# A change to a kernel

A Trainium2 kernel in Tile. Each change is traced through the code before it is run; then its result is given, and at the end why.

## The inputs

From the reference program:

~~~python
D_MODEL = 1024
BATCH = 1
SEQ = 256
DEPTH = 1
NSA_HEADS = 8
NSA_KV_GROUPS = 2
NSA_HEAD_DIM = 64
NSA_WIDTH = NSA_HEADS * NSA_HEAD_DIM
NSA_KV_WIDTH = NSA_KV_GROUPS * NSA_HEAD_DIM
CMP_LEN = 32
CMP_STRIDE = 16
CMP_HIDDEN = 256
SEL_BLOCK = 64
SEL_TOPN = 16
WINDOW = 512
Q_BLOCK = 128
ROPE_THETA = 500000.0
ROPE_DIM = NSA_HEAD_DIM // 4
RET_HEADS = 4
RET_QK_DIM = 128
RET_V_DIM = 256
RET_QK_WIDTH = RET_HEADS * RET_QK_DIM
RET_V_WIDTH = RET_HEADS * RET_V_DIM
RET_CHUNK = 128
RET_ROPE_BASE = 10000.0
RMS_EPS = 1e-6
GN_EPS = 1e-6
PROJ_SIZES = (
    NSA_WIDTH,
    NSA_KV_WIDTH,
    NSA_KV_WIDTH,
    NSA_KV_WIDTH,
    NSA_KV_WIDTH,
    NSA_KV_WIDTH,
    NSA_KV_WIDTH,
    NSA_HEADS * 3,
    NSA_WIDTH,
    RET_QK_WIDTH,
    RET_QK_WIDTH,
    RET_V_WIDTH,
    RET_V_WIDTH,
    D_MODEL,
    D_MODEL,
)
PROJ_TOTAL = sum(PROJ_SIZES)
N_MEM = 256
SSD_EXPAND = 2
D_INNER = SSD_EXPAND * D_MODEL
SSD_HEAD_DIM = 64
SSD_HEADS = D_INNER // SSD_HEAD_DIM
def setup_inputs(seed=0):
    out = dict(first_inputs(seed))
    for name, value in second_inputs(seed + 1).items():
        if name != "x":
            out[name + "_2"] = value
    return out
def setup_inputs(seed=0):
    import zlib
    import numpy as np
    out = dict(_drawn_inputs(seed))
    spreads = {}
    factors = {'b_nsa_gate': 3.271,
     'cmp_pe_k': 8.0,
     'cmp_pe_v': 6.053,
     'norm_mix_2': 2.699,
     'conv_b_2': 3.283,
     'ssd_norm_2': 3.26,
     'q_a_norm_2': 8.0,
     'kv_a_norm_2': 6.017,
     'norm_xattn_2': 8.0,
     'norm_mem_2': 8.0,
     'b_router_group_2': 29.56,
     'b_router_expert_2': 34.92,
     'norm_final_2': 7.885,
     'd_skip_2': 3.025,
     'norm_moe_2': 8.0}
    for name, (base, spread) in spreads.items():
        noise = np.random.default_rng([zlib.crc32(name.encode()), seed]).standard_normal(out[name].shape)
        drawn = base * np.exp(spread * noise) if base else spread * noise
        out[name] = jnp.asarray(drawn.astype(out[name].dtype))
    for name, factor in factors.items():
        out[name] = (out[name] * factor).astype(out[name].dtype)
    return out
~~~

## The kernel

This version passes the check below. Parts that the changes do not touch are left out, as marked.

~~~python
import math
from contextlib import ExitStack
import numpy as np
import concourse.bacc as bacc
import concourse.bass as bass
import concourse.tile as tile
from concourse import mybir
from concourse.bass_utils import run_bass_kernel_spmd
F32 = mybir.dt.float32
F32R = mybir.dt.float32r
I32 = mybir.dt.int32
AF = mybir.ActivationFunctionType
OP = mybir.AluOpType
AX = mybir.AxisListType
PSUM = bass.MemoryType.PSUM
# ... lines 16 to 21 stand in the diff
        self.at, self.parts, self.n = {}, [], 0
    def add(self, name, a):
        a = np.asarray(a)
        a = a.reshape(a.shape[0], -1)
        self.at[name] = (self.n, a.shape[1])
        self.n += a.shape[1]
        self.parts.append(a)
    def array(self):
        return np.ascontiguousarray(np.concatenate(self.parts, axis=1))
def constants():
    c = Packer()
    f = np.float32
    i = np.arange(P)
    c.add("tri", (i[:, None] <= i[None, :]).astype(f))
# ... lines 36 to 38 left out
    c.add("cm", np.concatenate([np.zeros((P, P), f), diag], axis=1))
# ... lines 40 to 43 left out
    pos = np.arange(256, dtype=f)
    ninv = (f(1.0) / (f(500000.0) ** (np.arange(0, 16, 2, dtype=f) / f(16)))).astype(f)
    nang = (pos[:, None] * ninv[None, :]).astype(f)
    rinv = (f(1.0) / (f(10000.0) ** np.linspace(0.0, 1.0, 64, dtype=f))).astype(f)
    rang = (pos[:, None] * rinv[None, :]).astype(f)
# ... lines 49 to 73 left out
def prepare(inp):
# ... lines 75 to 100 left out
    z, xbc, dt, qa, ckv, kr, gs, gm = (w[:, off[i]:off[i + 1]] for i in range(8))
# ... lines 102 to 118 left out
    w2 = [f[n].reshape(2, P, 64).transpose(1, 0, 2) for n in ("cmp_w2_k", "cmp_w2_v")]
# ... lines 120 to 127 left out
    wr = cat([g["w_router_group"], g["w_router_expert"]], axis=1)
# ... lines 129 to 140 left out
class K:
    def __init__(self, tc, t, at, dump=None):
        self.tc, self.nc, self.t, self.at = tc, tc.nc, t, at
        self.dump = dump or (lambda name, ap: None)
# ... lines 145 to 148 left out
    def sb(self, tag, shape, dt=F32):
        return self.pools[tag].tile(shape, dt, tag=tag, name=self.nm(tag))
    def ps(self, tag, shape):
        return self.pools[tag].tile(shape, F32, tag=tag, name=self.nm(tag))
    def c(self, name, which="cst"):
        o, n = self.at[which][name]
        return self.tiles[which][:, o:o + n]
    def piece(self, name, i, kc, n):
        nc = self.nc
        s = self.sb("w4", [P, kc, n])
        nc.sync.dma_start(out=s.rearrange("p k n -> p (k n)"), in_=self.t[name][i])
        h = self.sb("hl", [P, 2, kc, n], F32R)
        src = s.rearrange("p k n -> p (k n)")
# ... lines 162 to 168 left out
        mm(ps, l[0], r[0], start=first, stop=False)
        mm(ps, l[0], r[1], start=False, stop=False)
        mm(ps, l[1], r[0], start=False, stop=last)
    def tokmaj(self, name, i0, np_, kc, n, x, evac, tag="pa"):
        ps = [self.ps(tag, [P, 512])[:, :n] for _ in range(2)]
# ... lines 174 to 189 left out
        ps = [self.ps(tag, [P, 2, 256]) for _ in range(2)]
# ... lines 191 to 206 left out
        for _ in g:
            pass
    @staticmethod
    def weave(script, main):
        for s in script:
            if isinstance(s, int):
                for _ in range(s):
                    next(main, None)
            else:
                s()
# ... lines 217 to 224 left out
    def split(self, hi, lo, src, scale=None):
        nc = self.nc
        if scale is None:
            nc.scalar.activation(hi, src, AF.Copy)
            nc.vector.tensor_tensor(lo, src, hi.bitcast(F32), OP.subtract)
        else:
            nc.scalar.activation(hi, src, AF.Copy, scale=scale)
            nc.vector.scalar_tensor_tensor(lo, src, scale, hi.bitcast(F32), OP.mult, OP.subtract)
# ... lines 233 to 235 left out
    def rstd(self, ss, n):
        m = ss.shape[1]
        v = self.sb("sm", [P, 2, m])
        self.nc.vector.tensor_scalar(v[:, 0], ss, 1.0 / n, EPS, OP.mult, OP.add)
        self.nc.gpsimd.tensor_tensor(v[:, 1], v[:, 0], self.mhalf[:, :m], OP.pow)
        return v[:, 1]
    def sumsq(self, src, acc, junk):
        self.nc.scalar.activation(junk, src, AF.Square, accum_out=acc)
    def transposes(self, src, blocks, tag="pb"):
        ps = self.ps(tag, [P, len(blocks), 256])
# ... lines 246 to 249 left out
    def scaled(self, x):
        nc = self.nc
        xn = self.sb("a8", [P, 2, 1024])
        for t in range(2):
            ss = self.sb("sm", [P, 1])
# ... lines 255 to 258 left out
    def turns(self, h, xn, gain, tag="pb"):
# ... lines 260 to 266 left out
    def normed(self, x, gain):
        xn = self.scaled(x)
        h = self.sb("a16", [P, 2, 8, 256], F32R)
# ... lines 270 to 272 left out
    def rope(self, out, x, heads, half, cos, sin):
        nc = self.nc
        cb = cos[:, None, :].to_broadcast([P, heads, half])
        sb = sin[:, None, :].to_broadcast([P, heads, half])
        x1, x2 = x[:, :, 0:half], x[:, :, half:2 * half]
        t1 = self.sb("a2", [P, 2, heads, half])
        tt = nc.vector.tensor_tensor
# ... lines 280 to 285 left out
    def softmax(self, ps, n, keys, scale, mask, factor=None):
        nc = self.nc
        s = self.sb("a2", [P, n, keys])
        p = self.sb("a2", [P, n, keys])
# ... lines 290 to 302 left out
    def turned(self, p, t, pt):
        nc = self.nc
        if t == 0:
            tp = self.ps("pb", [P, 2, P])
            for b in range(2):
                nc.tensor.transpose(tp[:, b], p[:, b], self.ident)
            nc.scalar.activation(pt[:, :, 0:P], tp, AF.Copy)
        else:
            tp = self.ps("pb", [P, 2, 256])
            for b in range(2):
                for kt in range(2):
                    nc.tensor.transpose(tp[:, b, kt * P:(kt + 1) * P], p[:, b, kt * P:(kt + 1) * P], self.ident)
            nc.scalar.activation(pt[:, :, P:384], tp, AF.Copy)
    def run(self):
        self.pools, self.tiles = {}, {}
        with ExitStack() as outer:
            self.run_in(outer)
    def run_in(self, outer):
        tc, nc, t = self.tc, self.nc, self.t
        def pool(tag, bufs, ctx=outer, **kw):
            self.pools[tag] = ctx.enter_context(tc.tile_pool(name=tag, bufs=bufs, **kw))
        pool("one", 1)
        one = self.pools["one"]
        self.x0 = one.tile([P, 2, 1024], F32, tag="x0", name="x0")
        for i in range(2):
            nc.sync.dma_start(out=self.x0[:, i], in_=t["x"][:, i * 1024:(i + 1) * 1024])
        self.ident = one.tile([P, P], F32, tag="ident", name="ident")
        nc.scalar.dma_start(out=self.ident, in_=t["ident"])
        for which in ("vec", "cst"):
            n = t[which].shape[1]
            self.tiles[which] = one.tile([P, n], F32, tag=which, name=which)
            nc.scalar.dma_start(out=self.tiles[which], in_=t[which])
        n = t["row"].shape[1]
        self.tiles["row"] = one.tile([P, n], F32, tag="row", name="row")
        nc.scalar.dma_start(out=self.tiles["row"], in_=t["row"][0].partition_broadcast(P))
# ... lines 338 to 356 stand in the diff
        x = [self.x0[:, 0], self.x0[:, 1]]
        hh = self.normed(x, self.c("gpre", "vec"))
        h = self.chunks(hh)
        ncos, nsin = (self.c(n).rearrange("p (t d) -> p t d", t=2) for n in ("ncos", "nsin"))
        kcv = self.sb("a4", [P, 2, 512])
        def ev_k(t, ps):
            nc.scalar.activation(kcv[:, t], ps, AF.Copy)
            self.rope(kcv[:, t, 0:384].rearrange("p (g d) -> p g d", g=6), ps[:, 0:384].rearrange("p (g d) -> p g d", g=6),
                      6, 8, ncos[:, t], nsin[:, t])
        vsw = self.sb("a2", [P, 2, 256])
        gate = self.sb("a1", [P, 2, 24])
        def ev_v(t, ps):
            nc.scalar.activation(vsw[:, t], ps[:, 0:256], AF.Copy)
            nc.vector.tensor_tensor(gate[:, t], ps[:, 256:280], self.c("bgate", "row"), OP.add)
            nc.scalar.activation(gate[:, t], gate[:, t], AF.Tanh, scale=0.5)
            nc.vector.tensor_scalar(gate[:, t], gate[:, t], 0.5, 0.5, OP.mult, OP.add)
        qn = self.sb("a4", [P, 2, 512])
        def ev_q(t, ps):
            nc.scalar.activation(qn[:, t], ps, AF.Copy)
# ... lines 376 to 378 left out
        zn = self.sb("a4", [P, 4, 256])
        def ev_zn(j, ps):
            tz = self.sb("a2", [P, 2, 256])
            nc.scalar.activation(tz, ps, AF.Tanh, scale=0.5)
# ... lines 383 to 385 left out
        def ev_r(i):
            def ev(t, ps):
                if t == 0:
                    qk.append(self.sb("a4", [P, 2, 512]))
# ... lines 390 to 395 left out
                    s[key] = self.sb("a8", [P, 8, 256])
# ... lines 397 to 406 left out
                tz = self.sb("a2", [P, 512])
# ... lines 408 to 421 left out
        def late():
# ... lines 423 to 428 left out
        main = early()
# ... lines 430 to 433 left out
        onT = self.sb("a8", [P, 2, 4, 256], F32R)
# ... lines 435 to 438 left out
        main = late()
# ... lines 440 to 442 left out
        oR = self.sb("a16", [P, 2, 8, 256], F32R)
        og = s["og"]
        main = last()
# ... lines 446 to 458 left out
        npost = self.sb("a4", [P, 1024])
        nc.sync.dma_start(out=npost, in_=self.t["npost"][0].partition_broadcast(P))
        def ev_out(t, ps, xx):
            xn = xx[:, t]
            ss = self.sb("sm", [P, 2])
            for b in range(2):
                self.sumsq(ps[b], ss[:, b:b + 1], xn[:, 512 * b:512 * b + 512])
            s1 = self.sb("sm", [P, 1])
# ... lines 467 to 472 left out
        mem = self.sb("a8", [P, 2, 1024])
# ... lines 474 to 476 left out
            self.mh = self.sb("a16", [P, 2, 8, 256], F32R)
            for f in self.turns(self.mh, xm, self.c("norm_mem", "vec"), "pa"):
                f()
        acc = self.merge_out("wro", self.chunks(oR), 4, ta, tb, "wout", memory)
        xx = self.sb("a8", [P, 2, 1024])
# ... lines 482 to 484 left out
    def merge_out(self, wy, y, npc, ga, tb, wo, between=None):
        nc = self.nc
        mg = self.sb("a16", [P, 2, 8, 256], F32R)
        for nt in range(2):
            def ev(j, p, nt=nt):
                u = self.sb("a2", [P, 2, 256])
# ... lines 491 to 497 left out
        acc = [[self.ps("pb", [P, 512]) for _ in range(2)] for _ in range(2)]
# ... lines 499 to 510 left out
    def retention(self, qk, s):
        nc = self.nc
        T, at = [], []
        st = {}
        def turn(i):
            def f():
                q = self.sb("a4", [P, 4, 256])
# ... lines 518 to 528 left out
                ps = self.ps("pb", [P, 384])
                nc.tensor.matmul(ps[:, 0:256], kT[:, hh, 0:P], qT[:, hh], start=True, stop=True)
                nc.tensor.matmul(ps[:, 256:384], kT[:, hh, P:256], qT[:, hh, P:256], start=True, stop=True)
                a = self.sb("a2", [P, 384])
# ... lines 533 to 535 left out
        def outs(t, hp):
            def f():
# ... lines 538 to 540 left out
                po = self.ps("pb", [P, 2, 256])
# ... lines 542 to 547 left out
                bn = self.sb("sm", [P, 2, 6])
                mv = self.sb("sm", [P, 2, 2])
# ... lines 550 to 559 left out
    def compress(self, s):
# ... lines 561 to 565 left out
                f = self.sb("a2", [P, 16, 2, 16])
# ... lines 567 to 581 left out
                    a = self.sb("w4", [P, 4, 256])
# ... lines 583 to 594 left out
        def gelu():
            ht = self.ps("pb", [P, 2, 64])
            for j in range(2):
                nc.tensor.matmul(ht[:, j], s["hs"][:, j * P:(j + 1) * P], self.c("ssum"), start=True, stop=True)
            ge = s["ge"] = self.sb("a2", [P, 3, 2, 64])
# ... lines 600 to 611 left out
        def project():
            gv, rep = s["ge"][:, 2], s["rep"]
            w2 = self.c("cw2", "vec").rearrange("p (s j d) -> p s j d", s=2, j=2)
            kp = self.ps("pb", [P, 16])
# ... lines 616 to 624 left out
                vp = self.ps("pb", [P, 64])
                for j in range(2):
                    nc.tensor.matmul(vp, rep[:, j, g].rearrange("p r c -> p (r c)"), w2[:, 1, j], start=(j == 0), stop=(j == 1))
                z = self.sb("a1", [P, 4, 64])
# ... lines 629 to 631 left out
    def nsa(self, kcv, qn, vsw, gate):
        nc = self.nc
        scale = 64 ** -0.5
        cadd = self.c("cmpadd").rearrange("p (t c) -> p t c", t=2)
        c01 = self.c("cmp01").rearrange("p (t c) -> p t c", t=2)
        oT = self.sb("a4", [P, 4, 256])
# ... lines 638 to 646 left out
                a = self.sb("a2", [P, 2, 256])
# ... lines 648 to 653 left out
            q = self.sb("a4", [P, 4, 256])
# ... lines 655 to 663 left out
                ps = [self.ps("pb", [P, 4, 16]) for _ in range(2)]
# ... lines 665 to 668 left out
                pc = self.sb("a1", [P, 8, 32])
                nc.gpsimd.memset(pc, 0.0)
                sc = self.sb("a1", [P, 8, 16])
# ... lines 672 to 683 left out
                pcp = self.ps("pb", [P, 2, P])
# ... lines 685 to 688 left out
        def rows(hh, g, t):
# ... lines 690 to 695 left out
                ps = self.ps("pb", [P, 2, n])
# ... lines 697 to 701 left out
        def turn(hh, g, t):
# ... lines 703 to 705 left out
        def out(hh):
            def f():
                po = self.ps("pb", [P, 256])
# ... lines 709 to 722 left out
                for i in range(n):
                    for g in range(2):
                        sl, l, r = ops[g][i]
# ... lines 726 to 728 left out
        flow = [(hh, g, t) for hh in range(4) for g in range(2) for t in range(2)]
        build, h0, h1, h2, h3, gelu, project = self.compress(s)
# ... lines 731 to 744 left out
    def trig(self):
        nc, one = self.nc, self.pools["one"]
# ... lines 747 to 769 left out
    def block2(self):
        nc = self.nc
        vec = lambda n: self.c(n, "vec")
        self.trig()
        xn = self.scaled([self.x0[:, 0], self.x0[:, 1]])
        mk = self.memory_keys()
        for _ in range(5):
            next(mk)
        uu = self.sb("a16", [P, 2, 8, 256], F32R)
        u = self.chunks(uu)
        self.weave([x for f in self.turns(uu, xn, vec("norm_mix")) for x in (f, 1)], mk)
        self.finish(mk)
        qan = self.sb("a4", [P, 2, 384])
        ckn = self.sb("a2", [P, 2, 256])
        kpe = self.sb("st", [P, 2, 32])
        dtr = self.sb("st", [P, 2, 32])
        def ev_a(t, ps):
            ss = self.sb("sm", [P, 1])
# ... lines 788 to 792 left out
        def ev_c(t, ps):
            ss = self.sb("sm", [P, 1])
# ... lines 795 to 809 left out
        def tile_z(g):
            def f():
                z = s["z", g] = self.sb("a4", [P, 4, 256])
                def ev(j, ps):
                    th = self.sb("a2", [P, 2, 256])
# ... lines 815 to 821 left out
                    s[key] = self.sb("a8", [P, 8, 256])
# ... lines 823 to 845 left out
        main = stream()
# ... lines 847 to 853 left out
        half = self.pools["one"].tile([P, 2, 16], F32, tag="half", name="half")
# ... lines 855 to 866 left out
            self.mh = self.sb("a16", [P, 2, 8, 256], F32R)
            nc.sync.dma_start(out=self.mh.bitcast(F32), in_=self.mt)
        acc = self.merge_out("wso", y, 8, s["ga"], s["tb"], "wo", memory)
# ... lines 870 to 874 left out
    def steps(self, v):
        nc = self.nc
        keep = self.pools["one"].tile([P, 3, 64], F32, tag="steps", name="steps")
        m, a, an = (keep[:, i] for i in range(3))
        s = {}
        def softplus():
            w = s["w"] = self.sb("a2", [P, 6, 64])
            vv = v.rearrange("p t h -> p (t h)")
            ab, uu, w1, ln, d, dt = (w[:, i] for i in range(6))
# ... lines 884 to 902 left out
            ps = self.ps("pb", [P, 64])
# ... lines 904 to 909 left out
            pt = self.ps("pb", [64, P])
            nc.tensor.transpose(pt, a, self.ident)
            at = self.sb("a1", [64, P])
# ... lines 913 to 916 left out
    def conv(self, nt, u, blk, out):
# ... lines 918 to 920 left out
        def ev(j, ps):
            th = self.sb("a2", [P, 2, 256])
# ... lines 923 to 932 left out
    def mla(self, qan, ckn, kpe, steps):
        nc = self.nc
        vec = lambda n: self.c(n, "vec")
        oT = self.sb("a16", [P, 2, 8, 256], F32R)
        s = {}
        def tsplit(x, n, gain):
            h = self.sb("a8", [P, 2, n, 256], F32R)
# ... lines 940 to 947 left out
            ps = self.ps("pb", [32, 256])
# ... lines 949 to 967 left out
                o = self.sb("a8", [96, 8, 256])
# ... lines 969 to 983 left out
        def rows(hf, pr, t):
# ... lines 985 to 988 left out
                ps = self.ps("pb", [P, 2, n])
# ... lines 990 to 995 left out
        def turn(hf, pr, t):
# ... lines 997 to 999 left out
        def out(hf, pr):
            def f():
                po = self.ps("pb", [P, 256])
# ... lines 1003 to 1012 left out
        flow = [(hf, pr, t) for hf in range(2) for pr in range(4) for t in range(2)]
# ... lines 1014 to 1027 left out
    def ssd(self, g, s, dth, half, ys, need_z):
        nc = self.nc
        dsk, gain = half[:, 0], half[:, 1]
# ... lines 1031 to 1038 left out
            cps = self.ps("pb", [P, 384])
# ... lines 1040 to 1065 left out
                ps = self.ps("pb", [P, 512])
# ... lines 1067 to 1075 left out
        def outs(j):
            def f():
                xd, xe, dec, moff, xs = v["xd"], v["xe"], v["dec"], v["moff"], s["xs", g]
                po = self.ps("pb", [P, 2, 256])
# ... lines 1080 to 1100 left out
        def norm():
            s1 = self.sb("a1", [P, 256])
            nc.vector.tensor_reduce(out=s1, in_=v["sq"].rearrange("p b n -> p n b"), axis=AX.X, op=OP.add)
            pr = self.ps("pb", [P, 2])
# ... lines 1105 to 1107 left out
            dg = self.sb("a1", [P, 2, P])
            pd = self.ps("pb", [P, 256])
# ... lines 1110 to 1113 left out
            v["y"] = self.sb("a8", [P, 2, 4, 256], F32R)
        def final(j):
            def f():
                z, y = s["z", g], v["y"]
                for k in (2 * j, 2 * j + 1):
                    nc.vector.scalar_tensor_tensor(z[:, k], z[:, k], gain[:, 4 * g + k:4 * g + k + 1], v["pd"], OP.mult, OP.mult)
                c = slice(2 * j, 2 * j + 2)
                self.split(y[:, 0, c], y[:, 1, c], z[:, c])
                if j == 1:
                    ys.append(self.chunks(y))
                    self.dump(f"ys{g}", y[:, 0])
# ... lines 1125 to 1128 left out
    def memory_keys(self):
        nc = self.nc
        self.mt = self.pools["dram"].tile([P, 2, 8, 256], F32, tag="mt", name="mt")
        nc.sync.dma_start(out=self.mt, in_=self.mh.bitcast(F32))
        kT = self.sb("a8", [P, 8, 256])
        for nt in range(2):
            def ev(j, ps, nt=nt):
                nc.scalar.activation(kT[:, 4 * nt + 2 * j:4 * nt + 2 * j + 2], ps, AF.Copy)
            yield from self.featmaj("wxkv", 4 * nt, 4, 2, self.chunks(self.mh), ev)
        self.mk = self.pools["dram"].tile([P, 8, 256], F32, tag="mk", name="mk")
        nc.sync.dma_start(out=self.mk, in_=kT)
    def memory_values(self, vv):
        nc = self.nc
        for nt in range(2):
            def ev(t, ps, nt=nt):
                nc.scalar.activation(vv[:, t, 512 * nt:512 * nt + 512], ps, AF.Copy)
            yield from self.tokmaj("wxkv", 8 + 4 * nt, 4, 2, 512, self.chunks(self.mh), ev)
# ... lines 1146 to 1151 stand in the diff
        for _ in range(5):
            next(mv)
        hh = self.sb("a16", [P, 2, 8, 256], F32R)
        h = self.chunks(hh)
        self.weave([x for f in self.turns(hh, xn, vec("norm_xattn")) for x in (f, 1)], mv)
        self.finish(mv)
        kT = self.sb("a8", [P, 8, 256])
        nc.sync.dma_start(out=kT, in_=self.mk)
        qT = self.sb("a8", [P, 8, 256])
        def queries():
            for nt in range(2):
                def ev_q(j, ps, nt=nt):
                    nc.scalar.activation(qT[:, 4 * nt + 2 * j:4 * nt + 2 * j + 2], ps, AF.Copy)
                yield from self.featmaj("wxq", 4 * nt, 4, 2, h, ev_q)
        scale = 256 ** -0.5
        oT = self.sb("a16", [P, 2, 8, 256], F32R)
        s = {}
        def rows(hp, t):
            ps = self.ps("pb", [P, 2, 256])
# ... lines 1171 to 1174 left out
            p = self.sb("a2", [P, 2, 256])
            st = self.sb("st", [P, 3, 2])
            nc.vector.tensor_reduce(out=st[:, 0], in_=ps, axis=AX.X, op=OP.max)
            nc.vector.tensor_scalar(st[:, 0], st[:, 0], -scale, None, OP.mult)
            for b in range(2):
                nc.scalar.activation(p[:, b], ps[:, b], AF.Exp, bias=st[:, 0, b:b + 1], scale=scale,
                                     accum_out=st[:, 1, b:b + 1])
            nc.vector.reciprocal(st[:, 2], st[:, 1])
# ... lines 1183 to 1185 left out
        def turn(hp, t):
            p = s.pop((hp, t))
            if t == 0:
                s["pt", hp] = [self.sb("a4", [P, 2, 2, 256])]
            tp = self.ps("pb", [P, 2, 256])
            for b in range(2):
                for kt in range(2):
                    nc.tensor.transpose(tp[:, b, kt * P:(kt + 1) * P], p[:, b, kt * P:(kt + 1) * P], self.ident)
            nc.scalar.activation(s["pt", hp][0][:, :, :, t * P:(t + 1) * P], tp.rearrange("p b (k n) -> p b k n", k=2), AF.Copy)
        def out(hp):
            pt = s["pt", hp][0]
            for b in range(2):
                hd = 2 * hp + b
                po = self.ps("pb", [P, 2, 256])
                for db in range(2):
                    c = slice(hd * 256 + db * P, hd * 256 + db * P + P)
                    for kt in range(2):
                        nc.tensor.matmul(po[:, db], vv[:, kt, c], pt[:, b, kt], start=(kt == 0), stop=(kt == 1))
                c = slice(2 * hd, 2 * hd + 2)
# ... lines 1205 to 1217 stand in the diff
        out(1)
        self.into(acc, "wxo", self.chunks(oT), (2, 3))
        for t in range(2):
            for half in range(2):
                c = slice(512 * half, 512 * half + 512)
                nc.vector.tensor_tensor(self.x0[:, t, c], acc[t][half], self.x0[:, t, c], OP.add)
# ... lines 1224 to 1266 stand in the diff
            red(out=mx, in_=v, axis=AX.X, op=OP.max)
            tt(hot, v, mx[:, :, None].to_broadcast([P, 2, n]), OP.is_equal)
            cand = self.sb("sm", [P, 2, n])
            idx = self.sb("sm", [P, 2])
            ib = io[:, None, 0:n].to_broadcast([P, 2, n])
            stt(cand, hot, -64.0, ib, OP.mult, OP.add)
            red(out=idx, in_=cand, axis=AX.X, op=OP.min)
            ts(idx, idx, 64.0, None, OP.add)
            tt(hot, ib, idx[:, :, None].to_broadcast([P, 2, n]), OP.is_equal)
        rt = self.sb("m1", [P, 256])
        o = [0]
        def tmp(*shape):
            n = int(np.prod(shape))
# ... lines 1280 to 1372 stand in the diff
        tt, ts, stt, red = nc.vector.tensor_tensor, nc.vector.tensor_scalar, nc.vector.scalar_tensor_tensor, nc.vector.tensor_reduce
        w = self.sb("m1", [P, 5, 32])
        cnt, ng, ca, cb, cx = (w[:, i] for i in range(5))
        ps = self.ps("pb", [P, 32])
        for t in range(2):
            nc.tensor.matmul(ps, self.c("ones"), cho[:, t], start=(t == 0), stop=(t == 1))
        nc.vector.tensor_copy(cnt, ps)
        ts(ng, cnt, 32.0, None, OP.is_gt)
        for r in range(2, 8):
            stt(ng, cnt, 32.0 * r, ng, OP.is_gt, OP.add)
        nc.vector.tensor_copy(ca, ng)
        for d in (1, 2, 4, 8, 16):
            nc.vector.tensor_copy(cb[:, 0:d], ca[:, 0:d])
            tt(cb[:, d:], ca[:, d:], ca[:, :32 - d], OP.add)
            ca, cb = cb, ca
        tt(cx, ca, ng, OP.subtract)
        ints = self.sb("m1", [P, 2, 1], I32)
        nc.vector.tensor_copy(ints[:, 0], ca[:, 31:32])
        it = self.sb("m1", [P, 1])
        nc.vector.memset(it, 0.0)
        rounds = nc.values_load(ints[0:1, 0, 0:1], min_val=0, max_val=15)
        with tc.For_i(0, rounds):
            v = self.sb("m1", [P, 6, 32])
            hot, j1, j2 = v[:, 0], v[:, 1], v[:, 2]
            one = v[:, 3:5].rearrange("p a b -> p (a b)")
            ts(hot, ca, it, None, OP.is_gt)
            ts(j1, cx, it, None, OP.is_gt)
            tt(hot, hot, j1, OP.subtract)
            tt(j1, hot, io, OP.mult)
# ... lines 1402 to 1409 stand in the diff
            nc.sync.dma_start(out=wd.rearrange("p k n -> p (k n)"), in_=self.t["wdn"][bass.ds(e, 1)].rearrange("o p n -> p (o n)"))
            tt(j1, hot, cx, OP.mult)
            red(out=one[:, 1:2], in_=j1, axis=AX.X, op=OP.add)
            tt(one[:, 1:2], it, one[:, 1:2], OP.subtract)
            ts(one[:, 1:2], one[:, 1:2], 1.0, 32.0, OP.add, OP.mult)
            sel = self.sb("m1", [P, 2, 32], F32R)
            for t in range(2):
                tt(j1, hot, pos[:, t], OP.mult)
                red(out=one[:, 2 + t:3 + t], in_=j1, axis=AX.X, op=OP.add)
                tt(j2, hot, cmb[:, t], OP.mult)
                red(out=one[:, 4 + t:5 + t], in_=j2, axis=AX.X, op=OP.add)
                tt(one[:, 2 + t:3 + t], one[:, 2 + t:3 + t], one[:, 1:2], OP.subtract)
                ts(sel[:, t], io, one[:, 2 + t:3 + t], None, OP.is_equal)
            nc.vector.tensor_scalar(it, it, 1.0, None, OP.add)
            ps = self.ps("pb", [P, 8, 32])
            for c in range(8):
                cs = slice(c * P, c * P + P)
                for i, (src, t) in enumerate(((th, 0), (tl, 0), (th, 1), (tl, 1))):
                    nc.tensor.matmul(ps[:, c], src[:, t, cs], sel[:, t], start=(i == 0), stop=(i == 3))
            xg = self.sb("m1", [P, 8, 32])
            tt(xg, ps, self.c("norm_moe", "vec")[:, :, None].to_broadcast([P, 8, 32]), OP.mult)
            pg = self.ps("pb", [32, 512])
            for k in range(8):
                nc.tensor.matmul(pg, xg[:, k], wu[k // 4][:, k % 4], start=(k == 0), stop=(k == 7))
            pw = self.ps("pb", [32, 2])
            s32 = sel.bitcast(F32)
            for t in range(2):
                nc.tensor.matmul(pw[:, 0:1], s32[:, t], one[:, 4 + t:5 + t], start=(t == 0), stop=(t == 1))
            cw = self.sb("sm", [32, 1])
            ts(cw, pw[:, 0:1], 0.5, None, OP.mult)
            a = self.sb("m1", [32, 256])
            nc.scalar.activation(a, pg[:, 0:256], AF.Tanh, scale=0.5)
            stt(a, a, 1.0, pg[:, 0:256], OP.add, OP.mult)
            stt(a, a, cw, pg[:, 256:512], OP.mult, OP.mult)
            pa = self.ps("pb", [P, 2, 32])
            for k in range(2):
                nc.tensor.transpose(pa[:, k], a[:, k * P:(k + 1) * P], self.ident[0:32, 0:32])
            aT = self.sb("m1", [P, 2, 32])
            nc.vector.tensor_copy(aT, pa)
            pT = self.ps("pb", [32, 256])
            for t in range(2):
# ... lines 1451 to 1471 stand in the diff
            nc.tensor.matmul(pw, s32[:, t], cmb[:, t, 4 * q:4 * q + 4], start=(t == 0), stop=(t == 1))
        wj = self.sb("sm", [P, 4])
        cw = self.sb("sm", [P, 1])
        nc.vector.scalar_tensor_tensor(wj, pw, 0.5, self.c("quad"), OP.mult, OP.mult, accum_out=cw)
        pT = self.ps("pb", [P, 256])
        for t in range(2):
            nc.tensor.transpose(pT[:, t * P:(t + 1) * P], s32[:, t], self.ident)
        sT = self.sb("m1", [P, 256], F32R)
        nc.vector.tensor_copy(sT, pT)
        pg = self.ps("pb", [P, 512])
        for k in range(8):
            for e in range(4):
                nc.tensor.matmul(pg[32 * e:32 * e + 32], xg[:, k, 32 * e:32 * e + 32], up[4 * (k // 4) + e][:, k % 4],
                                 start=(k == 0), stop=(k == 7))
        a = self.sb("m1", [P, 256])
        nc.scalar.activation(a, pg[:, 0:256], AF.Tanh, scale=0.5)
        nc.vector.scalar_tensor_tensor(a, a, 1.0, pg[:, 0:256], OP.add, OP.mult)
        nc.vector.scalar_tensor_tensor(a, a, cw, pg[:, 256:512], OP.mult, OP.mult)
        pa = self.ps("pb", [P, 2, P])
        for k in range(2):
            nc.tensor.transpose(pa[:, k], a[:, k * P:(k + 1) * P], self.ident)
        aT = self.sb("m1", [P, 2, P])
        nc.vector.tensor_copy(aT, pa)
        y = self.sb("m8", [P, 2, 1024], F32R)
        for half in range(2):
            c = slice(512 * half, 512 * half + 512)
            py = self.ps("pb", [P, 512])
            for k in range(2):
                for e in range(4):
                    nc.tensor.matmul(py[32 * e:32 * e + 32], aT[:, k, 32 * e:32 * e + 32], dn[e][:, k, c],
                                     start=(k == 0), stop=(k == 1))
            self.split(y[:, 0, c], y[:, 1, c], py)
            for t in range(2):
                for i in range(2):
                    nc.tensor.matmul(acc[t][half], sT[:, t * P:(t + 1) * P], y[:, i, c],
                                     start=(q == 0 and i == 0), stop=(q == 7 and i == 1))
def build(arrays, at, dumps=None, upto=None):
# ... lines 1509 to 1512 left out
    with tile.TileContext(nc) as tc:
        dump = None
        if dumps is not None:
            def dump(name, ap):
                d = nc.dram_tensor(f"dbg_{name}", list(ap.shape), F32, kind="ExternalOutput").ap()
                dumps.append(name)
                nc.sync.dma_start(out=d, in_=ap.bitcast(F32) if ap.dtype == F32R else ap)
# ... lines 1520 to 1522 left out
    arrays, at = prepare(inputs)
# ... lines 1524 to 1526 left out
~~~

## The check

Each version is built for the chip and then run in the instruction-level simulator with its race detector on. The run must end, and the outputs must be finite and agree with the reference within bounds. A version can fail by a data race, a semaphore race, a deadlock, NaN or inf, wrong values, a read of memory that it has not written, or a refusal by the build. The simulator fills memory that was never written with NaN and refuses most reads of bytes that still belong to an earlier tile. Tile gives a tile its slot at its first write; tiles of one tag take their slots in the order in which the code first writes them, while other ready work may be reordered; a deadlock over slots is found when the kernel is built.

## Change 1, to the kernel above

~~~diff
--- before.py
+++ after.py
@@ -16,6 +16,7 @@
 P = 128
 NEG = -1.0e30
 EPS = 1e-6
+NA, NB = 9, 9
 HEAD_ORDER = [0, 4, 1, 5, 2, 6, 3, 7]
 class Packer:
     def __init__(self):
@@ -338,19 +339,30 @@
         self.mhalf = one.tile([P, 8], F32, tag="mhalf", name="mhalf")
         nc.gpsimd.memset(self.mhalf, -0.5)
         pool("dram", 1, space=bass.MemoryType.DRAM)
-        pool("pa", 3, space=PSUM)
-        pool("pb", 5, space=PSUM)
         for tag, bufs in (("sm", 10), ("st", 6)):
             pool(tag, bufs)
-        with ExitStack() as ctx:
-            for tag, bufs in (("w4", 5), ("hl", 4), ("a16", 2), ("a2", 9), ("a1", 6), ("a8", 7), ("a4", 9)):
+        with ExitStack() as late, ExitStack() as ctx:
+            pool("pa", 3, ctx, space=PSUM)
+            pool("pb", 5, ctx, space=PSUM)
+            for tag, bufs in (("w4", 5), ("hl", 4), ("a16", 2)):
                 pool(tag, bufs, ctx)
-            self.block1()
-            self.block2()
-            self.cross()
-        with ExitStack() as ctx:
-            for tag, bufs in (("m8", 8), ("m4", 2), ("m1", 10), ("we", 14)):
-                pool(tag, bufs, ctx, reuse_waits="tile")
+            with ExitStack() as mid:
+                for tag, bufs in (("a2", 9), ("a1", 6), ("a8", 7), ("a4", 9)):
+                    pool(tag, bufs, mid, side="right")
+                self.block1()
+                self.block2()
+            pool("wa", NA, late, side="right", reuse_waits="tile")
+            self.weights = self.experts()
+            self.ahead = []
+            with ExitStack() as mid:
+                for tag, bufs in (("a8", 4), ("a4", 2), ("a2", 2)):
+                    pool(tag, bufs, mid, reuse_waits="tile")
+                self.cross()
+            ctx.close()
+            for tag, bufs in (("th", 2), ("m8", 3), ("keep", 1), ("m1", 10), ("sl", 2), ("wb", NB)):
+                pool(tag, bufs, late, reuse_waits="tile")
+            pool("pa", 4, late, space=PSUM, reuse_waits="tile")
+            pool("pb", 4, late, space=PSUM, reuse_waits="tile")
             self.moe()
     def block1(self):
         nc = self.nc
@@ -1146,6 +1158,9 @@
     def cross(self):
         nc = self.nc
         vec = lambda n: self.c(n, "vec")
+        self.wr = self.pools["one"].tile([P, 8, 36], F32, tag="wr", name="wr")
+        nc.vector.tensor_tensor(self.wr, vec("wr").rearrange("p (k n) -> p k n", k=8),
+                                vec("norm_moe")[:, :, None].to_broadcast([P, 8, 36]), OP.mult)
         xn = self.scaled([self.x0[:, 0], self.x0[:, 1]])
         vv = self.sb("a8", [P, 2, 1024])
         mv = self.memory_values(vv)
@@ -1205,13 +1220,16 @@
                 self.split(oT[:, 0, c], oT[:, 1, c], po)
         main = queries()
         do = lambda f, *a: lambda: f(*a)
-        self.weave([5, do(rows, 0, 0), 1, do(rows, 0, 1), 1, do(turn, 0, 0), 1, do(turn, 0, 1)], main)
+        get = self.fetch
+        self.weave([1, get, 1, get, 1, get, 1, get, 1, do(rows, 0, 0), get, 1, do(rows, 0, 1), get, 1, do(turn, 0, 0), get,
+                    1, do(turn, 0, 1), get], main)
         self.finish(main)
         rows(1, 0)
         rows(1, 1)
         out(0)
         acc = [[self.ps("pa", [P, 512]), self.ps("pa", [P, 512])], [self.ps("pa", [P, 512]), self.ps("pb", [P, 512])]]
         self.into(acc, "wxo", self.chunks(oT), (0,))
+        self.fetch(NA - len(self.ahead))
         turn(1, 0)
         turn(1, 1)
         self.into(acc, "wxo", self.chunks(oT), (1,))
@@ -1224,43 +1242,34 @@
         self.dump("h2", self.x0)
     def moe(self):
         nc = self.nc
-        vec = lambda n: self.c(n, "vec")
-        gain = vec("norm_moe")
         x = self.x0
-        loads = self.experts()
-        ahead = [next(loads) for _ in range(14)]
-        def slab():
-            w = ahead.pop(0)
-            n = next(loads, None)
-            if n is not None:
-                ahead.append(n)
-            return w
+        self.fetch(NA + NB - len(self.ahead) - 1)
+        th = self.sb("th", [P, 2, 1024], F32R)
+        tl = self.sb("th", [P, 2, 1024], F32R)
         xn = self.sb("m8", [P, 2, 1024])
-        th = self.sb("m8", [P, 2, 1024], F32R)
-        tl = self.sb("m8", [P, 2, 1024], F32R)
+        tT = self.sb("m8", [P, 2, 8, P])
+        wr = self.wr
+        lg = self.sb("m1", [P, 2, 36])
         for t in range(2):
             ss = self.sb("sm", [P, 1])
             self.sumsq(x[:, t], ss, xn[:, t])
             r = self.rstd(ss, 1024)
             nc.vector.tensor_scalar(xn[:, t], x[:, t], r, None, OP.mult)
-        tT = self.sb("m8", [P, 8, 256])
-        for c in range(0, 8, 2):
-            ps = self.ps("pb", [P, 2, 256])
-            for t in range(2):
-                for b in range(2):
-                    nc.tensor.transpose(ps[:, b, t * P:(t + 1) * P], xn[:, t, (c + b) * P:(c + b + 1) * P], self.ident)
-            for b in range(2):
-                nc.scalar.activation(tT[:, c + b], ps[:, b], AF.Copy, scale=gain[:, c + b:c + b + 1])
-        for t in range(2):
-            self.split(th[:, t], tl[:, t], xn[:, t])
-        wr = vec("wr").rearrange("p (k n) -> p k n", k=8)
-        lg = self.sb("m1", [P, 2, 36])
-        for t in range(2):
+            for c in range(0, 8, 4):
+                ps = self.ps("pb", [P, 4, P])
+                for b in range(4):
+                    nc.tensor.transpose(ps[:, b], xn[:, t, (c + b) * P:(c + b + 1) * P], self.ident)
+                if c == 0:
+                    nc.scalar.activation(tT[:, t, c:c + 4], ps, AF.Copy)
+                else:
+                    nc.vector.tensor_copy(tT[:, t, c:c + 4], ps)
             ps = self.ps("pb", [P, 36])
             for k in range(8):
-                nc.tensor.matmul(ps, tT[:, k, t * P:(t + 1) * P], wr[:, k], start=(k == 0), stop=(k == 7))
+                nc.tensor.matmul(ps, tT[:, t, k], wr[:, k], start=(k == 0), stop=(k == 7))
             nc.vector.tensor_tensor(lg[:, t], ps, self.c("br", "row"), OP.add)
         self.dump("lg", lg)
+        for t in range(2):
+            nc.scalar.activation(th[:, t], xn[:, t], AF.Copy)
         io = self.c("iota32")
         tt, ts, stt, red = nc.vector.tensor_tensor, nc.vector.tensor_scalar, nc.vector.scalar_tensor_tensor, nc.vector.tensor_reduce
         def first_max(v, n, mx, hot):
@@ -1280,93 +1289,118 @@
             a = rt[:, o[0]:o[0] + n]
             o[0] += n
             return a if len(shape) == 1 else a.rearrange("p (a b) -> p a b", a=shape[0])
+        keep = self.sb("keep", [P, 3, 2, 32])
+        cho, cmb, pos = (keep[:, i] for i in range(3))
         gmx, ghot = tmp(2), tmp(2, 4)
         first_max(lg[:, :, 0:4], 4, gmx, ghot)
-        ge, gs, gw = tmp(2, 4), tmp(2), tmp(2)
-        tt(ge, lg[:, :, 0:4], gmx[:, :, None].to_broadcast([P, 2, 4]), OP.subtract)
-        nc.scalar.activation(ge, ge, AF.Exp)
-        red(out=gs, in_=ge, axis=AX.X, op=OP.add)
-        nc.vector.reciprocal(gw, gs)
+        gb = ghot[:, :, :, None].to_broadcast([P, 2, 4, 8])
         em = self.sb("m1", [P, 2, 4, 8])
-        for t in range(2):
-            tt(em[:, t], lg[:, t, 4:36].rearrange("p (g e) -> p g e", g=4), ghot[:, t][:, :, None].to_broadcast([P, 4, 8]), OP.mult)
+        tt(em, lg[:, :, 4:36].rearrange("p t (g e) -> p t g e", g=4), gb, OP.mult)
         ein = tmp(2, 8)
         red(out=ein, in_=em.rearrange("p t g e -> p t e g"), axis=AX.X, op=OP.add)
         m1, m2, h1, h2 = tmp(2), tmp(2), tmp(2, 8), tmp(2, 8)
         first_max(ein, 8, m1, h1)
         stt(ein, h1, -3.0e38, ein, OP.mult, OP.add)
         first_max(ein, 8, m2, h2)
-        w1, w2 = tmp(2), tmp(2)
-        tt(w2, m2, m1, OP.subtract)
-        nc.scalar.activation(w2, w2, AF.Exp)
-        ts(w1, w2, 1.0, None, OP.add)
-        nc.vector.reciprocal(w1, w1)
-        tt(w1, w1, gw, OP.mult)
-        tt(w2, w2, w1, OP.mult)
         both, wgt = tmp(2, 8), tmp(2, 8)
         tt(both, h1, h2, OP.add)
-        tt(h1, h1, w1[:, :, None].to_broadcast([P, 2, 8]), OP.mult)
-        tt(h2, h2, w2[:, :, None].to_broadcast([P, 2, 8]), OP.mult)
-        tt(wgt, h1, h2, OP.add)
-        cho = self.sb("m1", [P, 2, 32])
-        cmb = self.sb("m1", [P, 2, 32])
         for t in range(2):
-            gb = ghot[:, t][:, :, None].to_broadcast([P, 4, 8])
-            tt(cho[:, t].rearrange("p (g e) -> p g e", g=4), gb, both[:, t:t + 1].to_broadcast([P, 4, 8]), OP.mult)
-            tt(cmb[:, t].rearrange("p (g e) -> p g e", g=4), gb, wgt[:, t:t + 1].to_broadcast([P, 4, 8]), OP.mult)
-        self.dump("cmb", cmb)
+            tt(cho[:, t].rearrange("p (g e) -> p g e", g=4), gb[:, t], both[:, t:t + 1].to_broadcast([P, 4, 8]), OP.mult)
         pp = self.ps("pb", [P, 3, 32])
         nc.tensor.matmul(pp[:, 0], self.c("stri"), cho[:, 0], start=True, stop=True)
         nc.tensor.matmul(pp[:, 1], self.c("stri"), cho[:, 1], start=True, stop=False)
         nc.tensor.matmul(pp[:, 1], self.c("ones"), cho[:, 0], start=False, stop=True)
-        pos = self.sb("m1", [P, 2, 32])
+        for t in range(2):
+            tt(tl[:, t], xn[:, t], th[:, t].bitcast(F32), OP.subtract)
         stt(pos, cho, -4096.0, pp[:, 0:2], OP.mult, OP.add)
         ts(pos, pos, 4096.0, None, OP.add)
-        sel = self.sb("m8", [P, 2, 32, 32], F32R)
-        for e in range(4):
-            for t in range(2):
-                es = slice(8 * e, 8 * e + 8)
-                tt(sel[:, t, es], pos[:, t, es][:, :, None].to_broadcast([P, 8, 32]), io[:, None, :].to_broadcast([P, 8, 32]), OP.is_equal)
-        acc = [[self.ps("pa", [P, 512]), self.ps("pa", [P, 512])], [self.ps("pa", [P, 512]), self.ps("pb", [P, 512])]]
-        xg = None
+        acc = [[self.ps("pa", [P, 512]) for _ in range(2)] for _ in range(2)]
+        gain = self.c("norm_moe", "vec")
         for q in range(8):
             if q % 2 == 0:
+                sel = self.sb("sl", [P, 2, 8, 32], F32R)
+                for t in range(2):
+                    es = slice(4 * q, 4 * q + 8)
+                    tt(sel[:, t], pos[:, t, es][:, :, None].to_broadcast([P, 8, 32]), io[:, None, :].to_broadcast([P, 8, 32]),
+                       OP.is_equal)
                 xg = self.sb("m8", [P, 8, 256])
                 for c in range(0, 8, 2):
                     ps = self.ps("pb", [P, 2, 256])
                     for b in range(2):
                         cs = slice((c + b) * P, (c + b + 1) * P)
                         for i, (src, t) in enumerate(((th, 0), (tl, 0), (th, 1), (tl, 1))):
-                            nc.tensor.matmul(ps[:, b], src[:, t, cs], sel[:, t, 4 * q:4 * q + 8].rearrange("p e s -> p (e s)"),
+                            nc.tensor.matmul(ps[:, b], src[:, t, cs], sel[:, t].rearrange("p e s -> p (e s)"),
                                              start=(i == 0), stop=(i == 3))
                     for b in range(2):
                         nc.scalar.activation(xg[:, c + b], ps[:, b], AF.Copy, scale=gain[:, c + b:c + b + 1])
-            self.quad(q, slab, xg[:, :, (q % 2) * P:(q % 2) * P + P], sel[:, :, 4 * q:4 * q + 4], cmb, acc)
+            if q == 0:
+                ge, gs, gw = tmp(2, 4), tmp(2), tmp(2)
+                tt(ge, lg[:, :, 0:4], gmx[:, :, None].to_broadcast([P, 2, 4]), OP.subtract)
+                nc.scalar.activation(ge, ge, AF.Exp)
+                red(out=gs, in_=ge, axis=AX.X, op=OP.add)
+                nc.vector.reciprocal(gw, gs)
+                w1, w2 = tmp(2), tmp(2)
+                tt(w2, m2, m1, OP.subtract)
+                nc.scalar.activation(w2, w2, AF.Exp)
+                ts(w1, w2, 1.0, None, OP.add)
+                nc.vector.reciprocal(w1, w1)
+                tt(w1, w1, gw, OP.mult)
+                tt(w2, w2, w1, OP.mult)
+                tt(h1, h1, w1[:, :, None].to_broadcast([P, 2, 8]), OP.mult)
+                tt(h2, h2, w2[:, :, None].to_broadcast([P, 2, 8]), OP.mult)
+                tt(wgt, h1, h2, OP.add)
+                for t in range(2):
+                    tt(cmb[:, t].rearrange("p (g e) -> p g e", g=4), gb[:, t], wgt[:, t:t + 1].to_broadcast([P, 4, 8]), OP.mult)
+                self.dump("cmb", cmb)
+            j = 4 * (q % 2)
+            self.quad(q, xg[:, :, 32 * j:32 * j + P], sel[:, :, j:j + 4], cmb, acc)
+            if q == 3:
+                self.overflow(cho, pos, cmb, th, tl)
+        nf = self.sb("m8", [P, 1024])
+        nc.scalar.dma_start(out=nf, in_=self.t["nfin"][0].partition_broadcast(P))
+        y = self.sb("m8", [P, 2, 1024])
+        for half in range(2):
+            c = slice(512 * half, 512 * half + 512)
+            for t in range(2):
+                tt(x[:, t, c], acc[t][half], x[:, t, c], OP.add)
         for t in range(2):
+            ss = self.sb("sm", [P, 2])
             for half in range(2):
                 c = slice(512 * half, 512 * half + 512)
-                tt(x[:, t, c], acc[t][half], x[:, t, c], OP.add)
-        self.overflow(cho, pos, cmb, th, tl)
-        nf = self.sb("m4", [P, 1024])
-        nc.scalar.dma_start(out=nf, in_=self.t["nfin"][0].partition_broadcast(P))
-        for t in range(2):
-            y = self.sb("m4", [P, 1024])
-            ss = self.sb("sm", [P, 1])
-            self.sumsq(x[:, t], ss, y)
-            r = self.rstd(ss, 1024)
-            stt(y, x[:, t], r, nf, OP.mult, OP.mult)
-            nc.sync.dma_start(out=self.t["out"][0, t * P:(t + 1) * P], in_=y)
+                self.sumsq(x[:, t, c], ss[:, half:half + 1], y[:, t, c])
+            tt(ss[:, 0:1], ss[:, 0:1], ss[:, 1:2], OP.add)
+            r = self.rstd(ss[:, 0:1], 1024)
+            for half in range(2):
+                c = slice(512 * half, 512 * half + 512)
+                stt(y[:, t, c], x[:, t, c], r, nf[:, c], OP.mult, OP.mult)
+                (nc.sync if half else nc.scalar).dma_start(out=self.t["out"][0, t * P:(t + 1) * P, c], in_=y[:, t, c])
     def experts(self):
+        nc = self.nc
+        n = 0
         for q in range(8):
-            for i in range(2):
+            for i in range(3):
+                w = []
                 for e in range(4):
-                    w = self.sb("we", [P, 4, 512])
-                    self.nc.sync.dma_start(out=w.rearrange("p k n -> p (k n)"), in_=self.t["wgu"][2 * (4 * q + e) + i])
-                    yield w
+                    w.append(self.sb("wa" if n % (NA + NB) < NA else "wb", [P, 2048]))
+                    n += 1
+                    if i == 2 and q == 7:
+                        continue
+                    nc.sync.dma_start(out=w[e], in_=self.t["wgu"][2 * (4 * q + e) + i] if i < 2 else self.t["wdn"][4 * q + e])
+                    yield w[e]
+        for half in range(2):
+            c = slice(512 * half, 512 * half + 512)
             for e in range(4):
-                w = self.sb("we", [P, 2, 1024])
-                self.nc.sync.dma_start(out=w.rearrange("p k n -> p (k n)"), in_=self.t["wdn"][4 * q + e])
-                yield w
+                src = self.t["wdn"][28 + e].rearrange("p (k n) -> p k n", k=2)
+                nc.sync.dma_start(out=w[e].rearrange("p (k n) -> p k n", k=2)[:, :, c], in_=src[:, :, c])
+        yield from w
+    def fetch(self, n=1):
+        for _ in range(n):
+            w = next(self.weights, None)
+            if w is not None:
+                self.ahead.append(w)
+    def slab(self):
+        self.fetch()
+        return self.ahead.pop(0)
     def overflow(self, cho, pos, cmb, th, tl):
         nc, tc = self.nc, self.tc
         io = self.c("iota32")
@@ -1402,8 +1436,8 @@
             red(out=one[:, 0:1], in_=j1, axis=AX.X, op=OP.add)
             nc.vector.tensor_copy(ints[:, 1], one[:, 0:1])
             e = nc.values_load(ints[0:1, 1, 0:1], engines=[mybir.EngineType.SP], min_val=0, max_val=31)
-            wu = [self.sb("we", [P, 4, 512]) for _ in range(2)]
-            wd = self.sb("we", [P, 2, 1024])
+            wu = [self.sb("m8", [P, 4, 512]) for _ in range(2)]
+            wd = self.sb("m8", [P, 2, 1024])
             gu = self.t["wgu"].rearrange("(e i) p n -> e i p n", i=2)
             for i in range(2):
                 nc.sync.dma_start(out=wu[i].rearrange("p k n -> p (k n)"), in_=gu[bass.ds(e, 1), i].rearrange("o p n -> p (o n)"))
@@ -1451,21 +1485,21 @@
                 nc.tensor.transpose(pT[:, t * P:(t + 1) * P], s32[:, t], self.ident)
             sT = self.sb("m1", [32, 256])
             nc.vector.tensor_copy(sT, pT)
-            y = self.sb("m4", [32, 1024])
             for half in range(2):
                 c = slice(512 * half, 512 * half + 512)
                 py = self.ps("pb", [32, 512])
                 for k in range(2):
                     nc.tensor.matmul(py, aT[:, k], wd[:, k, c], start=(k == 0), stop=(k == 1))
-                nc.vector.tensor_copy(y[:, c], py)
+                y = self.sb("sl", [32, 512])
+                nc.vector.tensor_copy(y, py)
                 for t in range(2):
-                    po = self.ps("pa", [P, 512])
-                    nc.tensor.matmul(po, sT[:, t * P:(t + 1) * P], y[:, c], start=True, stop=True)
+                    po = self.ps("pb", [P, 512])
+                    nc.tensor.matmul(po, sT[:, t * P:(t + 1) * P], y, start=True, stop=True)
                     tt(self.x0[:, t, c], po, self.x0[:, t, c], OP.add)
-    def quad(self, q, slab, xg, sel, cmb, acc):
-        nc = self.nc
-        up = [slab() for _ in range(8)]
-        dn = [slab() for _ in range(4)]
+    def quad(self, q, xg, sel, cmb, acc):
+        nc = self.nc
+        up = [self.slab().rearrange("p (k n) -> p k n", k=4) for _ in range(8)]
+        dn = [self.slab().rearrange("p (k n) -> p k n", k=2) for _ in range(4)]
         s32 = sel.bitcast(F32).rearrange("p t e s -> p t (e s)")
         pw = self.ps("pb", [P, 4])
         for t in range(2):
~~~

### Trace

1. Hunks in order.
   - Constants: `NA, NB = 9, 9`.
   - `run_in`: PSUM pools move into `ctx`. The `a2`, `a1`, `a8` and `a4` pools move to a right-side `mid` that closes after `block2`. `wa` opens on the right, and a smaller `a8/a4/a2` set serves `cross`. After `ctx.close()` come `th`, `m8`, `keep`, `m1`, `sl`, `wb`, and new `pa` (4) and `pb` (4).
   - `cross`: a `wr` tile with the gain folded in, and `fetch` calls in the weave.
   - `moe`: per-token-tile transposes, delayed hi/lo split, per-pair `sel`, delayed weights, `overflow` after quad 3, halved output.
   - `experts`, `fetch`, `slab`: 96 slabs over two tags.
   - `overflow`: `wu`/`wd` in `m8`, `y` in `sl`, `po` in `pb`.
   - `quad`: slabs taken through `self.slab()`.

2. Pool lifetimes. `late` is entered before `ctx`, and `ctx.close()` empties `ctx` before the new `pa`/`pb` open, so PSUM holds 3+5 banks, then 4+4. On the right, the first `mid` closes before `wa` opens. Does `cross` use a tile from a closed pool? It reads `self.mh` (`a16`, in `ctx`), `self.mk` (DRAM), `self.x0` (`one`). None is closed.

3. Space, in KiB per partition.
   - Block phase: `w4` 5×4, `hl` 4×8, `a16` 2×16, `a2` 9×2, `a1` 6×1, `a8` 7×8, `a4` 9×4 = 20+32+32+18+6+56+36 = 200. The passing code holds the same 200.
   - `cross`: 84 + `wa` 72 + 32+8+4 = 200.
   - `moe`: `wa` 72 + `wb` 72 + `th` 16 + `m8` 24 + `keep` 0.75 + `m1` 10 + `sl` 4 = 198.75.
   - The added permanent item is `wr`, 8×36×4 = 1152 bytes in `one`. The peak therefore grows by 1152 bytes over an accepted layout. The widths of `cst`, `vec` and `row` are left out, so the absolute total cannot be formed. A small space risk stays open.

4. Small pools in `cross`.
   - `a8`: `xn`, `vv`, `kT`, `qT` are exactly four.
   - `a4`: one `pt` per `hp`, two in all.
   - `a2`: `rows(0,0)`, `rows(0,1)`, then both turns consume them before `rows(1,0)`, `rows(1,1)`. Two slots suffice.
   - `a16`: `mh`, `hh`, then `oT` after `mh`'s last read by `self.finish(mv)`. No slot cycle.

5. The weave. The old script advances `main` 5+1+1+1 = 8 times with `rows(0,0)` after five. The new one has 1 five times before `rows(0,0)`, then three more. There are eight `get`s, then `self.fetch(NA - len(self.ahead))` fetches one: slabs 0..8. Does this touch `wb` before it exists? The tag test is `n % 18 < 9`; slab 8 is the last `wa`, and the generator stops at its `yield`. It resumes only in `moe`, after `wb` opens.

6. Slab ring. In `moe`, `fetch(9+9-9-1)` gives 8, so 17 are ahead. Slab call 1 fetches 17 and pops 0; call 2 fetches 18, which wants slab 0's `wa` slot. Its release is quad 0's matmuls, which come later in code. Is that a cycle? Quad 0 needs slabs 0..11, all issued earlier on SP, so the waiting DMA blocks nothing quad 0 needs. Call m fetches slab m+16. At call 48 slab 64 waits for slab 46, a quad 3 slab whose loads are already issued.

7. The tail of `experts`. For q=7, i=2 the four tiles get n = 92..95 without a write, and the half-width DMAs run at the next `next`, at call 76. They want the slots of 74..77 (all `wa`, residues 2..5). Quad 6 reads slabs 72..83, all fetched already (the last earlier fetch is 91). No cycle. First-write order is 92, 93, 94, 95, as created. Both halves of both `k` are written: `[:, :, c]` for c = 0:512 and 512:1024. `yield from w` gives the last list, which is q=7's down weights. Total 96 slabs for 8×12 calls; `fetch` tolerates exhaustion and the last pop finds an entry.

8. Router. `wr[p,k,n]` is multiplied by `norm_moe[p,k]`; before, `tT[:, c]` was scaled by `gain[:, c]`. The same product up to rounding. `tT[:, t, k]` has [P,P] as stationary, `wr[:, k]` 36 columns. The four fp32 transposes fill `[P,4,P]`, 2 KiB, one bank. ScalarE and VectorE drain different tiles, hence different banks. `wr` is written in `cross` before `moe` reads it, under Tile's dependency tracking.

9. Hi/lo split. `th` is the ScalarE copy; `tl` is `xn - th` before q=0's gather matmuls. Those are the two operations of `split`. Both live in their own two-slot tag. `xn`'s last read is this subtraction, so its `m8` slot can pass on.

10. Routing weights. Does the delayed block read overwritten values? It needs `lg`, `gmx`, `m1`, `m2`, `h1`, `h2`, `ghot`. `both` is taken before `h1` is scaled; `first_max` uses `cand` and `idx` in `sm`. Everything is still held in `rt` and `lg`. `rt` use: 10+16+4+32+32+12+4 = 110 of 256 columns. `cmb` is written at q=0 before `quad(0)`. `gb` with three free dimensions has the same rank as the existing `em` reduction; `gb[:, t]` gives [P,4,8].

11. `sel` per pair. For q=2, `es` = 8..15; `j` = 0 then 4, `32*j` = 0 then 128: the columns of experts 8..11 and 12..15. `sel[:, :, j:j+4]` keeps (e s) contiguous. `sl` holds two; `sel` for q=4 takes a slot whose readers ended with quad 1 or 3, or with the loop.

12. `m8` with three slots. Sequence: `xn`, `tT`, `xg0`, `y0`, `y1`, `xg2`, `y2`, `y3`. Live together at most: one `xg` and the `y`s in flight. In the loop `wu`, `wu`, `wd` need three at once; `xg2` and `y3` end in quad 3, before the loop, so three are free. In-loop `y` was moved to `sl`, so no fourth is needed. At the end `nf` and `y` fit.

13. `overflow` in the middle of the accumulation. Do its matmuls disturb `acc`? `acc` owns all four `pa` banks; `po` now uses `pb`. The Trainium skill's PSUM page states that a start-flagged matmul clears written-bits only in its own bank and quadrants, so `acc` continues validly with `start=False` in quad 4. `pb` serves `ps`, `pg`, `pw`, `pa`, `pT`, `py`, `po`; the fifth can take the slot of `ps`, read by `xg`. The overflow adds into `x0`, later joined by `acc`: order does not matter.

14. Loop and prefetched slabs. Slabs 48..64 are outstanding at loop entry. Each waits on slabs 30..46, whose readers all precede the loop, so a drain there can finish. Their later readers are after the loop, as for `th`. The semaphores are Tile's.

15. Output. Two square sums land in `ss` columns, are added, and `rstd` takes m=1. `y` is scratch, then overwritten by `stt`, then stored by halves covering 0:1024. Each read follows a tracked write.

16. Weighing. No cycle, stale read or index error follows from the printed lines. The riskiest new access is the mid-accumulation loop with slabs held over it; `po = self.ps("pb", [P, 512])` and the four-bank `pa` close it for PSUM, and the slab 46/64 count for slots. The remaining doubt is the 1152 bytes of `wr` and builder behaviour for the new pool sides. The forecast is a pass.

Verdict before the run: it passes the check (chance of passing: 82 in 100).

### Result

The version passed the check.

## Why change 1 passed

A near version deadlocked:

~~~text
DeadlockException: Deadlock detected!
Tile pb_1235_8684 (needed by I-8631, BassTileLoopBlock from kernel.py::1426) is waiting for a slot of tag 'pb' of pool 'pb' (bufs=5); only 1 of that tag's slots is held (by pb_1117_8045), but this control-flow block can't start until as many are free as its body uses.
Tile wb_1260_8819 (needed by I-8820, InstDMACopy from kernel.py::1386) is waiting for a slot of tag 'wb' of pool 'wb' (bufs=9); all of that tag's slots are held by wb_1185_8387, wb_1186_8389, wb_1187_8391, wb_1188_8393, wb_1189_8395, wb_1202_8481, wb_1212_8501, wb_1213_8503, wb_1259_8817.
[cut]
~~~

From that version to this one:

~~~diff
--- before.py
+++ after.py
@@ -340,9 +340,9 @@
         nc.gpsimd.memset(self.mhalf, -0.5)
         pool("dram", 1, space=bass.MemoryType.DRAM)
-        pool("pa", 3, space=PSUM)
-        pool("pb", 5, space=PSUM)
         for tag, bufs in (("sm", 10), ("st", 6)):
             pool(tag, bufs)
         with ExitStack() as late, ExitStack() as ctx:
+            pool("pa", 3, ctx, space=PSUM)
+            pool("pb", 5, ctx, space=PSUM)
             for tag, bufs in (("w4", 5), ("hl", 4), ("a16", 2)):
                 pool(tag, bufs, ctx)
@@ -362,4 +362,6 @@
             for tag, bufs in (("th", 2), ("m8", 3), ("keep", 1), ("m1", 10), ("sl", 2), ("wb", NB)):
                 pool(tag, bufs, late, reuse_waits="tile")
+            pool("pa", 4, late, space=PSUM, reuse_waits="tile")
+            pool("pb", 4, late, space=PSUM, reuse_waits="tile")
             self.moe()
     def block1(self):
@@ -1313,5 +1315,5 @@
         stt(pos, cho, -4096.0, pp[:, 0:2], OP.mult, OP.add)
         ts(pos, pos, 4096.0, None, OP.add)
-        acc = [[self.ps("pa", [P, 512]), self.ps("pa", [P, 512])], [self.ps("pa", [P, 512]), self.ps("pb", [P, 512])]]
+        acc = [[self.ps("pa", [P, 512]) for _ in range(2)] for _ in range(2)]
         gain = self.c("norm_moe", "vec")
         for q in range(8):
~~~

The easiest place to break was the call `if q == 3: self.overflow(...)`, which now runs in the middle of the accumulation. The `acc` tiles stay live across `tc.For_i`, because their matmuls stop only at `stop=(q == 7 and i == 1)`.

The near version's message gives the deciding rule, here for `pb`: this control-flow block cannot start until as many of that tag's slots are free as its body uses. There, `acc[1][1]` came from `pb` (bufs=5). The held tile `pb_1117_8045` is likely that one, since its last users are quads 4 to 7 and the reads after them, all behind the loop. The loop could therefore never start. The full `wb` tag is likely a consequence, as the readers of later slabs also stand behind the loop.

Three edits together prevent this. Closing `ctx` frees the 3+5 banks, `pool("pa", 4, late, ...)` and `pool("pb", 4, late, ...)` reopen them as 4+4, and `acc = [[self.ps("pa", [P, 512]) for _ in range(2)] for _ in range(2)]` puts all four accumulators in `pa`. Of the PSUM tags the loop asks only for `pb`, including `po = self.ps("pb", [P, 512])`, and nothing keeps a `pb` slot across it.

The original kernel also placed one accumulator in `pb`, but called `overflow` after `acc` had been added into `x`.

On a chip. No chip run of this version is shown, and a pass in the simulator leaves that open.

The trace in hindsight. The forecast was right. Step 13 decided it: `acc` owns all four `pa` banks and `po` uses `pb`. It closed the point through written-bits and reuse of slots, and did not test the loop's demand for free slots at entry, so the near fault was reached only in part. Step 12's count of three free `m8` slots and step 14's slabs 48..64 waiting on 30..46 recount correctly, as do the 110 columns of `rt` and the 200 and 198.75 KiB totals. The pass settles the doubt about the 1152 bytes of `wr` and the right-side pools in the build. Step 3 rested on left-out widths of `cst`, `vec` and `row`; step 4 partly on left-out lines of `cross`.

To carry over. When a Tile loop is moved between the first and last use of long-lived tiles, count for each tag the slots held across it against those its body asks for, since by the message the block needs them free before it starts.
